# A change to a kernel

A Trainium2 kernel in Tile for eight cores. Each change is traced through the code before it is run; then its result is given, and at the end why.

## The inputs

From the reference program:

~~~python
D_MODEL = 1024
BATCH = 1
SEQ = 256
DEPTH = 2
N_HEADS = 16
HEAD_DIM = D_MODEL // N_HEADS
CONV_WIDTH = 31
D_FF = ((8 * D_MODEL // 3) + 127) // 128 * 128
N_EXPERTS = 8
TOP_K = 2
Q_BLOCK = 128
EPS = 1e-6
N_A_LAYERS = (DEPTH + 1) // 2
N_B_LAYERS = DEPTH - N_A_LAYERS
N_DENSE = (DEPTH + 1) // 2
N_MOE = DEPTH // 2
FORGET_BIAS_MEAN = 2.0
N_MIXERS = 2
N_POOL_LAYERS = (DEPTH + 1) // 2
N_ATTN_LAYERS = DEPTH // 2
POOL_WINDOWS = (2, 4, 8, 16)
N_POOL_GROUPS = len(POOL_WINDOWS)
POOL_GC = D_MODEL // N_POOL_GROUPS
HEAD_DIM_2 = 64
N_HEADS_2 = D_MODEL // HEAD_DIM_2
N_KV_HEADS = 4
N_GROUPS = N_HEADS_2 // N_KV_HEADS
WINDOW = 128
BLOCK = 128
QKV_DIM = (N_HEADS_2 + 2 * N_KV_HEADS) * HEAD_DIM_2
D_FF_2 = 2816
CONV_W = 3
RMS_EPS = 1e-6
_drawn_inputs = setup_float32
def setup_float32(seed=0):
    out = dict(first_inputs(seed))
    for name, value in second_inputs(seed + 1).items():
        if name != "x":
            out[name + "_2"] = value
    return out
def setup_float32(seed=0):
    import zlib
    import numpy as np
    out = dict(_drawn_inputs(seed))
    spreads = {}
    factors = {'pool_b_2': 2.817, 'attn_b_qkv_2': 4.136, 'ffn_conv_b_2': 3.291}
    for name, (base, spread) in spreads.items():
        noise = np.random.default_rng([zlib.crc32(name.encode()), seed]).standard_normal(out[name].shape)
        drawn = base * np.exp(spread * noise) if base else spread * noise
        out[name] = jnp.asarray(drawn.astype(out[name].dtype))
    for name, factor in factors.items():
        out[name] = (out[name] * factor).astype(out[name].dtype)
    return out
def setup_inputs():
    return {k: jnp.asarray(v).astype(jnp.bfloat16) for k, v in setup_float32(0).items()}
~~~

## The kernel

This version passes the check below. Parts that the changes do not touch are left out, as marked.

~~~python
import numpy as np
import ml_dtypes
import concourse.bass as bass
import concourse.tile as tile
from concourse import mybir
A = mybir.AluOpType
AF = mybir.ActivationFunctionType
ET = mybir.EngineType
BF = mybir.dt.bfloat16
F32 = mybir.dt.float32
I32 = mybir.dt.int32
ALL = ("core_a", "core_b", "hbm")
# ... lines 13 to 27 left out
def _consts():
# ... lines 29 to 33 left out
    ones = np.ones((128, 128))
    cb = np.concatenate([eye, mean, sel, tri, ones], 1).astype(ml_dtypes.bfloat16)
    iota = np.broadcast_to(np.arange(1, 257)[None, :], (128, 256))
# ... lines 37 to 41 left out
    cf = np.concatenate([iota, causal, mprev, caus, dprev, dcur], 1).astype(ml_dtypes.bfloat16)
    pc = np.zeros((8, 140), np.float32)
    for c in range(8):
        for w, win in enumerate((2, 4, 8, 16)):
            t = 32 * c + np.arange(32)
            pc[c, w * 32:(w + 1) * 32] = 1.0 / np.minimum(t + 1, win)
        for h in range(2):
            pc[c, 128 + h] = np.exp2(np.float32(-0.5 * (2 * c + h + 1)))
        pc[c, 130 + c] = 1.0
    return cb, cf, pc
def kernel(tc, ins, outs):
# ... lines 53 to 57 left out
    cf_d = nc.inline_tensor(cf_np, name="cft")
    pc_d = nc.inline_tensor(pc_np, name="pct")
    pid = nc.sync.partition_id()
    V, S, T = nc.vector, nc.scalar, nc.tensor
# ... lines 62 to 64 left out
    with (
        tc.sbuf_pool(name="wp", bufs=1) as wp,
        tc.sbuf_pool(name="cp", bufs=1) as cp,
# ... lines 68 to 71 left out
    ):
        def wt(shape, name):
            return wp.tile(shape, BF, name=name, tag="w", bufs=WB)
        def ps(shape, dt=F32, name="ps"):
            return pp.tile(shape, dt, name=name, tag="ps")
# ... lines 77 to 85 left out
        pend, W = [], {}
        def item(name, shape, *dmas):
            pend.append((name, shape, dmas))
        def pump(n, after=None):
            for _ in range(n):
                if not pend:
                    return
                name, shape, dmas = pend.pop(0)
                if shape is None:
                    for o, src in dmas:
                        nc.sync.dma_start(out=o, in_=src)
                    continue
                t = wt(shape, name)
                W[name] = t
                for f, src in dmas:
                    d = nc.sync.dma_start(out=f(t), in_=src)
                    if after is not None:
                        tc.add_manual_dep(d.ins, after.ins.name, SYNC, reason="load window")
                        after = None
        kp = lambda ap: ap.rearrange("(k p) n -> p k n", p=128)
        full = lambda t: t[:]
        cols = lambda a, b: (lambda t: t[:, :, a:b])
# ... lines 108 to 114 stand in the diff
        pc = cp.tile([128, 140], F32, name="pc")
        bfc = cp.tile([128, 2], BF, name="bfc")
        snk = cp.tile([128, 2], BF, name="snk")
        bv = cp.tile([1, 64], BF, name="bv")
        rw = cp.tile([128, 8, 8], BF, name="rw")
        rb = cp.tile([32, 8], BF, name="rb")
        xo = cp.tile([32, 1024], BF, name="xo")
        nc.scalar.dma_start(out=cb[:], in_=cb_d[:, :])
        nc.scalar.dma_start(out=vrA[0:16], in_=r8(ins["mix_norm"]))
        xt = wt([128, 2, 1024], "xt")
        xv = ins["x"][0].rearrange("(b p) d -> p b d", p=128)
        nc.sync.dma_start(out=xt[:, 0], in_=xv[:, 0])
        nc.sync.dma_start(out=xt[:, 1], in_=xv[:, 1])
        nc.sync.dma_start(out=vrA[16:47], in_=ins["conv_w_dw"][0, :, bass.ds(pid * 128, 128)])
        nc.sync.dma_start(out=vrA[47:48], in_=ins["conv_b_dw"][0:1, bass.ds(pid * 128, 128)])
        nc.sync.dma_start(out=vrA[48:50], in_=ins["conv_b_in"][0].rearrange("(h c) -> h c", h=2)[:, bass.ds(pid * 128, 128)])
        wv = kp(ins["conv_w_in"][0])
        item("win", [128, 8, 256], (cols(128, 256), wv[:, :, bass.ds(pid * 128 + 1024, 128)]),
             (cols(0, 128), wv[:, :, bass.ds(pid * 128, 128)]))
        pump(1)
        def small(*dmas):
# ... lines 136 to 156 stand in the diff
                     (lambda t: t[:, :, 1], usrc[:, k0:k0 + n]))
        def ffn_dn_items(name, src):
            item(name + "d0", [128, 2, 1024], (full, kp(src[0:256])))
            item(name + "d1", [96, 1024], (full, src[256:352]))
        def ffn_in(name):
            return [W[f"{name}{k // 3 * 3}"][:, k % 3] for k in range(8)]
# ... lines 163 to 190 stand in the diff
        item("pw", [128, 4, 2, 256], (full, ins["pool_w_2"][0].rearrange("g (k p) d -> p g k d", p=128)))
        def ffn2_items(l):
            w = kp(ins["ffn_w_in_2"][l])
            ffn_items(f"ffb{l}", w[:, :, bass.ds(pid * 352, 352)], w[:, :, bass.ds(pid * 352 + 2816, 352)])
            ffn_dn_items(f"ffb{l}", ins["ffn_w_out_2"][l])
        ffn2_items(0)
        qkv = kp(ins["attn_w_qkv_2"][0])
        item("w2", [128, 8, 256], (cols(0, 128), qkv[:, :, bass.ds(pid * 128, 128)]),
             (cols(128, 192), qkv[:, :, bass.ds(kvs * 64 + 1024, 64)]),
             (cols(192, 256), qkv[:, :, bass.ds(kvs * 64 + 1280, 64)]))
        wv2 = kp(ins["attn_w_o_2"][0])
        for i in range(4):
            item(f"wo2{i}", [128, 2, 1024], (full, wv2[:, 2 * i:2 * i + 2, :]))
        ffn2_items(1)
        def pump_to(last, after=None, n=99):
# ... lines 206 to 212 stand in the diff
        zt_ = cp.tile([128, 512], BF, name="zt")
        V.memset(zt_[:], 0.0)
        V.memset(eps[:], 1e-6)
        up = cp.tile([128, 286], BF, name="up")
        V.memset(up[:, 0:30], 0.0)
        wm = pwm.tile([128, 512], F32, name="wm")
        def warm(n):
            for _ in range(n):
# ... lines 221 to 223 left out
        def bc(col, n):
            return col.unsqueeze(2).to_broadcast([128, 8, n])
# ... lines 226 to 230 left out
        def allgather_feat(h):
            ag = sb.tile([128, 8, 256], BF, name="ag", tag="ag", bufs=1)
            exchange(ag[:].rearrange("p k (r t) -> p k r t", r=8), h[:], repeat="R p k t -> S p k R t")
            return ag
        def send_tok(ys):
            rs = {b: keep([128, 1024], BF, "rc", f"rc{b}") for b in ys}
            with tc.collective(replica_groups=G8, shared_outs=[r[:] for r in rs.values()], sems=len(ys)) as cc:
                inc = {}
                for b, sem in zip(ys, cc.sems):
                    inc[b] = (sem, cc.remote_dma_broadcast_einops(rs[b][:], ys[b][:], remote_sem=sem, sizes=dict(j=16),
                                                                  rearrange="R (S j) f -> S (R j) f"))
                for b in ys:
                    cc.wait_inc(*inc[b], acquire=[rs[b][:]])
            return rs
# ... lines 245 to 250 left out
        def reduce_recv(rs, order=None):
            nb = len(rs)
            q = ps([128, 8, 16 * nb])
            first = None
            for b in rs:
                for ft in range(8):
                    m = T.matmul(q[:, ft, b * 16:(b + 1) * 16], lhsT=rs[b][:, ft * 128:(ft + 1) * 128], rhs=sel16,
# ... lines 258 to 260 left out
        def rstd_of(x, n, nxt=None):
            sq = tmp([128, 8, n], BF, "sq")
            S.activation(sq[:], x, AF.Square)
            q = ps([128, n])
# ... lines 265 to 267 left out
            S.activation(sd[:], q[:], AF.Sqrt, bias=eps[:])
            if nxt is not None:
                nxt()
            rs = tmp([128, n], F32, "rs")
            V.reciprocal(rs[:], sd[:])
            return rs
        def bcr(rs, n):
# ... lines 275 to 281 stand in the diff
                V.tensor_tensor(out=xg[:], in0=x, in1=bc(g, n), op=A.mult)
# ... lines 283 to 289 stand in the diff
        vvA = cp.tile([128, 50], F32, name="vvA")
        st0 = cp.tile([128, 2], F32, name="st0")
        junk = keep([128, 1024], BF, "junk", "rc0")
        junk2 = keep([128, 1024], BF, "junk2", "rc1")
        p_ = ps([128, 50], BF)
        T.transpose(p_[:], vrA[:], ident[0:50, 0:50])
        S.activation(junk[:], xt[:, 0], AF.Square, accum_out=st0[:, 0:1])
        S.copy(vvA[:], p_[:])
        V.scalar_tensor_tensor(out=junk2[:], in0=xt[:, 1], scalar=1.0, in1=xt[:, 1], op0=A.mult, op1=A.mult,
                               accum_out=st0[:, 1:2])
        mixg = [vvA[:, 0:8], vvA[:, 8:16]]
        sd0 = cp.tile([128, 2], F32, name="sd0")
        S.activation(sd0[:], st0[:], AF.Sqrt, scale=1.0 / 1024, bias=eps[:])
        S.preload_act_table(AF.Sigmoid)
        rs0 = cp.tile([128, 2], F32, name="rs0")
        V.reciprocal(rs0[:], sd0[:])
        dia = cp.tile([128, 2, 128], BF, name="dia")
        for b in range(2):
            V.tensor_scalar(out=dia[:, b], in0=ident, scalar1=rs0[:, b:b + 1], scalar2=None, op0=A.mult)
        h0 = sb.tile([128, 8, 256], BF, name="h0", tag="ag", bufs=1)
        win = W["win"]
        pa, pg = ps([128, 256]), ps([128, 256])
# ... lines 312 to 314 left out
        for kt in range(8):
            q = ps([128, 256])
# ... lines 317 to 325 left out
        for kt in range(5, 8):
# ... lines 327 to 329 left out
        wdw = lambda k: vvA[:, 16 + k:17 + k]
        for k in range(9):
            nc.gpsimd.tensor_scalar(out=dg[k], in0=ident, scalar1=wdw(k), scalar2=None, op0=A.mult)
        for k in range(9, 14):
            S.activation(dg[k], ident, AF.Copy, scale=wdw(k))
        for k in range(14, 20):
            V.tensor_scalar(out=dg[k], in0=ident, scalar1=wdw(k), scalar2=None, op0=A.mult)
        sg = tmp([128, 256], F32, "sg", 3)
        S.activation(sg[:], pg[:], AF.Sigmoid, bias=vvA[:, 49:50])
        S.preload_act_table(AF.Sqrt)
        V.scalar_tensor_tensor(out=up[:, 30:286], in0=pa[:], scalar=vvA[:, 48:49], in1=sg[:], op0=A.add, op1=A.mult)
        for k in range(20, 31):
            V.tensor_scalar(out=dg[k], in0=ident, scalar1=wdw(k), scalar2=None, op0=A.mult)
        q = ps([128, 256])
        for k in range(31):
# ... lines 345 to 363 stand in the diff
        x0 = xres()
        V.tensor_tensor(out=x0[:], in0=q[:], in1=bc(bout, 32), op=A.add)
        warm(2)
# ... lines 367 to 373 stand in the diff
        V.tensor_tensor(out=cd[:], in0=cu[:], in1=bcr(mu, 32), op=A.subtract)
        cg = tmp([128, 8, 32], F32, "xg")
        V.tensor_tensor(out=cg[:], in0=cd[:], in1=bc(lng, 32), op=A.mult)
        rs = rstd_of(cd[:], 32, pre(AF.Silu))
        warm(4)
        V.tensor_tensor(out=cg[:], in0=cg[:], in1=bcr(rs, 32), op=A.mult)
        V.tensor_tensor(out=cg[:], in0=cg[:], in1=bc(lnb, 32), op=A.add)
        zt = tmp([128, 8, 32], BF, "hn")
        S.activation(zt[:], cg[:], AF.Silu)
        S.preload_act_table(AF.Sqrt)
        q = ps([128, 8, 32])
        for ft in range(8):
            for kt in range(8):
                T.matmul(q[:, ft], lhsT=W[f"wout{kt // 2}"][:, kt % 2, ft * 128:(ft + 1) * 128], rhs=zt[:, kt],
                         start=kt == 0, stop=kt == 7)
        x1 = xres()
        V.tensor_tensor(out=x1[:], in0=x0[:], in1=q[:], op=A.add)
        dbg("x1", x1)
        FT = ((0, 128), (128, 128), (256, 96))
        perm = lambda ap: ap.rearrange("p (b s j) -> p s b j", b=2, j=16)
        nat = lambda ap: ap.rearrange("p (s b j) -> p s b j", b=2, j=16)
        class Down:
            def __init__(self, dn):
                self.dn, self.q = dn, {}
            def add(self, act, i):
                m = FT[i][1]
                ys = {}
                for b in range(2):
                    for hf in range(2):
                        if i == 0:
                            self.q[b, hf] = ps([128, 512])
                        q = self.q[b, hf]
                        T.matmul(q[:], lhsT=act[0:m, i, b * 128:(b + 1) * 128],
                                 rhs=self.dn[i][0:m, hf * 512:(hf + 1) * 512], start=i == 0, stop=i == 2)
# ... lines 408 to 414 stand in the diff
            act = sb.tile([128, 3, 256], BF, name="act", tag="act", bufs=1)
            D = Down(dn)
# ... lines 417 to 425 stand in the diff
                S.activation(sg[0:m], g[0:m], AF.Silu)
                V.tensor_tensor(out=perm(act[0:m, i]), in0=nat(sg[0:m]), in1=nat(u[0:m]), op=A.mult)
            S.preload_act_table(AF.Sqrt)
# ... lines 429 to 434 stand in the diff
            act = sb.tile([128, 3, 256], BF, name="act", tag="act", bufs=1)
            D = Down(dn)
            fin = None
            def finish(i, m, sg, c):
                V.tensor_tensor(out=perm(act[0:m, i]), in0=nat(sg[0:m]), in1=nat(c[0:m]), op=A.mult)
            for i, (f0, m) in enumerate(FT):
                us, cs = {}, {}
# ... lines 442 to 450 stand in the diff
                                 bias=vv2[0:m, i, 12 + l * 2 + h:13 + l * 2 + h])
                    cs[h] = c
                for h, t in ((1, 1), (1, 0), (0, 1), (0, 0)) if i == 2 else ((1, 1), (0, 1), (1, 0), (0, 0)):
                    o = 2 - t
                    V.scalar_tensor_tensor(out=cs[h][0:m, o:256], in0=us[h][0:m, 0:256 - o],
                                           scalar=vv2[0:m, i, l * 6 + t * 2 + h:l * 6 + t * 2 + h + 1],
                                           in1=cs[h][0:m, o:256], op0=A.mult, op1=A.add)
                sg = tmp([128, 256], F32, "sgf", 3)
                S.activation(sg[0:m], cs[1][0:m], AF.Silu)
                if fin is not None:
                    finish(*fin)
                fin = (i, m, sg, cs[0])
            finish(*fin)
            S.preload_act_table(AF.Sqrt)
# ... lines 465 to 481 stand in the diff
        for kt in range(8):
# ... lines 483 to 492 stand in the diff
            for kt in range(8):
                T.matmul(q[:], lhsT=lhs(kt), rhs=ag[:, kt], start=kt == 0, stop=kt == 7)
            return q
        UN = ((0, 0), (0, 1), (1, 0), (1, 1))
        def attend(src, mins, v, sinks):
            mx, p, pn = {}, {}, {}
            for h, qb in UN:
                n = 128 * (qb + 1)
                m_ = tmp([128, 4], F32, "mx", 4)
                s_in = src(h, qb, m_[:, 0:1])
# ... lines 503 to 507 left out
            po = ps([128, 256])
            pTs, ptps = {}, {}
            def weigh(h):
                pT = tmp([128, 3, 128], BF, "pT", 2)
                ptp = ps([128, 3, 128], BF)
                for qb in range(2):
                    n = 128 * (qb + 1)
                    m_, pp_ = mx[h, qb], p[h, qb]
                    if sinks is not None:
                        V.tensor_tensor(out=m_[:, 2:3], in0=m_[:, 2:3], in1=m_[:, 3:4], op=A.add)
# ... lines 518 to 520 left out
                    for kb in range(qb + 1):
                        T.transpose(ptp[:, qb + kb], pn[:, kb * 128:(kb + 1) * 128], ident)
                pTs[h], ptps[h] = pT, ptp
            def mix(h):
                hs = slice(h * 64, h * 64 + 64)
                pT, ptp = pTs[h], ptps[h]
                V.tensor_copy(pT[:, 0:1], ptp[:, 0:1])
                S.copy(pT[:, 1:3], ptp[:, 1:3])
                T.matmul(po[hs, 0:128], lhsT=v(h, 0), rhs=pT[:, 0], start=True, stop=True)
                T.matmul(po[hs, 128:256], lhsT=v(h, 0), rhs=pT[:, 1], start=True, stop=False)
                T.matmul(po[hs, 128:256], lhsT=v(h, 1), rhs=pT[:, 2], start=False, stop=True)
            weigh(0)
            weigh(1)
# ... lines 534 to 559 stand in the diff
        S.activation(ls[:, 1], ls[:, 1], AF.Exp, scale=-1.0)
        S.activation(ls[:, 1], ls[:, 1], AF.Ln, bias=1.0)
        v1 = keep([128, 2, 128], BF, "v", "v")
        V.tensor_copy(v1[:, 0], qv[:, 0, 0:128])
        S.copy(v1[:, 1], qv[:, 1, 0:128])
        qT = keep([128, 256], BF, "qT", "qT")
        kT = keep([128, 256], BF, "kT", "kT")
        q = proj(lambda kt: wq[:, kt])
        S.mul(qT[:], q[:], -0.125)
        V.scalar_tensor_tensor(out=ls[:, 0], in0=ls[:, 0], scalar=0.0, in1=ls[:, 1], op0=A.min, op1=A.subtract)
        hl = tmp([128, 2, 2, 2], BF, "hl", 1)
        V.tensor_copy(hl[:, 0], ls[:, 0])
        V.tensor_tensor(out=hl[:, 1], in0=ls[:, 0], in1=hl[:, 0], op=A.subtract)
        q = proj(lambda kt: wkv[:, kt, 130:258])
        V.tensor_copy(kT[:], q[:])
        triw = cb[:, 272:528]
        sc = {}
        for h, qb in UN:
            n = 128 * (qb + 1)
            q = ps([128, n])
# ... lines 580 to 583 left out
                    T.matmul(q[:, 128:256], lhsT=hl[:, part, 1, h:h + 1].to_broadcast([128, 128]), rhs=triw[:, 0:128],
                             start=False, stop=False)
            T.matmul(q[:, n - 128:n], lhsT=ident, rhs=cf[:, 384:512], start=False, stop=False)
            sc[h, qb] = q
        for h, qb in UN:
            hs = slice(h * 64, h * 64 + 64)
            T.matmul(sc[h, qb][:], lhsT=qT[hs, qb * 128:(qb + 1) * 128], rhs=kT[hs, 0:128 * (qb + 1)], start=False,
                     stop=True)
# ... lines 592 to 602 stand in the diff
        for kt in range(8):
            m = T.matmul(pl[:], lhsT=hf[:, kt], rhs=rwf[:, kt], start=kt == 0, stop=kt == 7)
        lg = tmp([32, 8], F32, "lg", 1)
        V.tensor_tensor(out=lg[:], in0=pl[:], in1=rb[:], op=A.add)
        m8 = tmp([32, 8], F32, "m8", 1)
        V.max(m8[:], lg[:])
        nm = tmp([32, 3], F32, "nm", 1)
        V.tensor_scalar(out=nm[:, 0:1], in0=m8[:, 0:1], scalar1=-1.0, scalar2=None, op0=A.mult)
        eg = tmp([32, 8], F32, "eg", 1)
        S.activation(eg[:], lg[:], AF.Exp, bias=nm[:, 0:1])
        S.preload_act_table(AF.Silu)
        hb = tmp([128, 8, 32], BF, "hn")
        V.tensor_copy(hb[:], hf[:])
        ptk = ps([32, 1024], BF)
        for kt in range(8):
            T.transpose(ptk[:, kt * 128:(kt + 1) * 128], hb[:, kt], ident)
        gt = tmp([32, 8], F32, "gt", 1)
        V.scalar_tensor_tensor(out=gt[:], in0=lg[:], scalar=m8[:, 1:2], in1=eg[:], op0=A.is_ge, op1=A.mult,
                               accum_out=nm[:, 1:2])
        V.reciprocal(nm[:, 2:3], nm[:, 1:2])
        V.tensor_scalar(out=gt[:], in0=gt[:], scalar1=nm[:, 2:3], scalar2=None, op0=A.mult)
        gall = sb.tile([128, 2, 8], F32, name="gall", tag="gall", bufs=1)
        exchange(gall[:], gt[:], sizes=dict(b=2, j=16), repeat="R (b j) f -> S (R j) b f")
        xh = tmp([128, 8, 16], BF, "xh", 1)
# ... lines 627 to 633 stand in the diff
            i0 = cc.remote_dma_broadcast_einops(hall[:], htk[:], remote_sem=cc.sems[0], sizes=dict(b=2, j=16),
                                                repeat="R (b j) f -> S (R j) b f")
            i1 = cc.remote_dma_broadcast_einops(xha[:], xh[:].rearrange("p k t -> p (k t)"), remote_sem=cc.sems[1],
                                                repeat="R p f -> S p R f")
            cc.wait_inc(cc.sems[0], i0, acquire=[hall[:]])
            cc.wait_inc(cc.sems[1], i1, acquire=[xha[:]])
        ge = tmp([128, 2], F32, "ge", 1)
        gm = tmp([128, 8], F32, "gm", 2)
        for b in range(2):
            V.tensor_tensor_reduce(out=gm[:], in0=gall[:, b], in1=pc[:, 130:138], scale=1.0, scalar=0.0, op0=A.mult,
                                   op1=A.add, accum_out=ge[:, b:b + 1])
# ... lines 645 to 652 stand in the diff
        warm(5)
        cnt = tmp([1, 1], I32, "cnt", 1)
        V.tensor_copy(cnt[:], pq[0:1, 2:3])
        pos = tmp([128, 2], F32, "pos", 1)
        V.tensor_tensor(out=pos[:], in0=pq[:, 0:2], in1=mk[:], op=A.mult)
        def select(base):
            sel = keep([128, 2, NS], BF, "sel", "sel", 2)
            sgw = keep([128, 2, NS], BF, "sgw", "sgw", 2)
            for b in range(2):
                V.tensor_scalar(out=sel[:, b], in0=cf[:, base:base + NS], scalar1=pos[:, b:b + 1], scalar2=None,
                                op0=A.is_equal)
            for b in range(2):
                V.tensor_scalar(out=sgw[:, b], in0=cf[:, base:base + NS], scalar1=pos[:, b:b + 1],
                                scalar2=ge[:, b:b + 1], op0=A.is_equal, op1=A.mult)
            return sel, sgw
        def gather(sel):
            hx = keep([128, 8, NS], BF, "hx", "ag")
            for half in range(2):
                q = ps([128, 4, NS])
                for i in range(4):
                    ft = half * 4 + i
                    for b in range(2):
                        T.matmul(q[:, i], lhsT=hall[:, b, ft * 128:(ft + 1) * 128], rhs=sel[:, b], start=b == 0, stop=b == 1)
                if half == 0:
                    V.tensor_copy(hx[:, 0:4], q[:])
                else:
                    S.copy(hx[:, 4:8], q[:])
            return hx
        def spread(sgw, st):
            q = ps([NS, 2, 128], BF)
            for b in range(2):
                T.transpose(q[:, b], sgw[:, b], ident)
# ... lines 685 to 687 left out
        def expert(hx, yx, gu, dn):
            axs = [keep([128, 11, NS], BF, "ax0", "ax", 2), keep([128, 11, NS], BF, "ax1", "ax", 2)]
            ax = [axs[i // 11][:, i % 11] for i in range(22)]
            for ft in range(22):
                g, u = ps([128, NS]), ps([128, NS])
                o = (ft % 2) * 128
                if ft % 2 == 0:
                    wgc, wuc = gu(ft // 2)
# ... lines 696 to 700 left out
                S.activation(sg[:], g[:], AF.Silu)
                V.tensor_tensor(out=ax[ft], in0=sg[:], in1=u[:], op=A.mult)
                between(ft)
            yq = [ps([NS, 512]), ps([NS, 512])]
            for ft in range(22):
                if ft % 2 == 0:
                    wdc = dn(ft // 2)
                for hf_ in range(2):
                    T.matmul(yq[hf_][:], lhsT=ax[ft], rhs=wdc[:, ft % 2, hf_ * 512:(hf_ + 1) * 512],
                             start=ft == 0, stop=ft == 21)
            pre_ = []
            for b, hf_ in SO[:4]:
                q = ps([128, 512])
# ... lines 714 to 716 left out
            S.copy(yx[:, 512:1024], yq[1][:])
# ... lines 718 to 725 left out
        with tc.If(nreg > NS):
# ... lines 727 to 730 left out
            with tc.For_i(0, 22) as i_:
                tg = ov([128, 2, 8, 128], "og")
                td = keep([128, 1024], BF, "od", "ys0")
                nc.sync.dma_start(out=tg[:, 0], in_=gsrc[:, :, bass.ds(i_ * 128, 128)])
                nc.sync.dma_start(out=tg[:, 1], in_=usrc[:, :, bass.ds(i_ * 128, 128)])
                nc.sync.dma_start(out=td[:], in_=ins["moe_w_down"][0, 0][bass.ds(i_ * 128, 128), :])
                g, u = ps([128, NS]), ps([128, NS])
# ... lines 738 to 742 left out
                S.activation(sg[:], g[:], AF.Silu)
                a_ = tmp([128, NS], BF, "axo", 2)
                V.tensor_tensor(out=a_[:], in0=sg[:], in1=u[:], op=A.mult)
                for hf_ in range(2):
                    q = ps([NS, 512])
                    T.matmul(q[:], lhsT=a_[:], rhs=td[:, hf_ * 512:(hf_ + 1) * 512], start=True, stop=True)
                    sl = slice(hf_ * 512, (hf_ + 1) * 512)
                    V.tensor_tensor(out=yacc[:, sl], in0=yacc[:, sl], in1=q[:], op=A.add)
# ... lines 751 to 753 left out
        def gu_m(c):
            if c:
                pump_to("ffb0d1", None, 2)
            return W.pop(f"mg{c}"), W.pop(f"mu{c}")
        def dn_m(c):
            if c:
                pump_to("ffb0d1", None, 1)
            return W.pop(f"md{c}")
        st = keep([NS, 3, 128], BF, "st", "st")
        yx = keep([NS, 1024], BF, "yx", "hall")
        gm_ = cp.tile([128, 8], F32, name="gm_")
        pbs = cp.tile([128, 8], F32, name="pbs")
        f2 = cp.tile([128, 8], F32, name="f2")
        g2m = cp.tile([128, 8, 128], BF, name="g2m")
        eps2 = cp.tile([128, 1], F32, name="eps2")
        hsel = tmp([128, 128], F32, "hsel", 1)
        def between(ft):
            if ft == 0:
                spread(sgw, st)
            elif ft == 2:
                V.tensor_tensor(out=gm_[:], in0=fing, in1=nmix[0], op=A.mult)
                V.tensor_tensor(out=pbs[:], in0=plb, in1=plsc, op=A.mult)
                V.tensor_tensor(out=f2[:], in0=fing, in1=fing, op=A.mult)
                V.memset(eps2[:], 1e-12)
                V.memset(hsel[:], 0.0)
            elif 3 <= ft < 11:
                V.tensor_scalar(out=g2m[:, ft - 3], in0=onesM, scalar1=f2[:, ft - 3:ft - 2], scalar2=None, op0=A.mult)
            elif 11 <= ft < 18:
                r = ft - 11
                V.scalar_tensor_tensor(out=hsel[:], in0=xha[:, r], scalar=pc[:, 131 + r:132 + r], in1=hsel[:],
                                       op0=A.mult, op1=A.add)
# ... lines 785 to 787 left out
        for b in (2, 0, 1):
            y = ytile(b)
            for hf_ in range(2):
                sl = slice(hf_ * 512, (hf_ + 1) * 512)
                if pre_:
                    q = pre_.pop(0)
                else:
                    q = ps([128, 512])
# ... lines 796 to 799 left out
                else:
                    S.copy(y[:, sl], q[:])
# ... lines 802 to 804 left out
        xe = cp.tile([128, 8, 48], F32, name="xe")
        V.tensor_tensor(out=xe[:, :, 0:16], in0=hsel[:].rearrange("p (k t) -> p k t", t=16), in1=q[:, :, 32:48], op=A.add)
        V.tensor_tensor(out=xe[:, :, 16:48], in0=x3[:], in1=q[:, :, 0:32], op=A.add)
# ... lines 808 to 811 left out
        V.tensor_tensor(out=hh[:], in0=xe[:], in1=bc(gm_[:], 48), op=A.mult)
        xb = tmp([128, 8, 32], F32, "xb", 1)
        V.tensor_tensor(out=xb[:], in0=xe[:, :, 16:48], in1=bc(fing, 32), op=A.mult)
        q = ps([128, 96])
        for kt in range(8):
            T.matmul(q[:, 0:48], lhsT=onesM, rhs=sq2[:, kt], start=kt == 0, stop=kt == 7)
        for kt in range(8):
# ... lines 819 to 822 left out
        V.scalar_tensor_tensor(out=m2[:], in0=m1[:], scalar=1e-6, in1=q[:, 48:96], op0=A.mult, op1=A.add)
# ... lines 824 to 829 left out
        V.tensor_tensor(out=hh[:], in0=hh[:], in1=bcr(rr, 48), op=A.mult)
        r1_ = tmp([128, 32], F32, "r1", 1)
        V.reciprocal(r1_[:], sd1[:])
        nc.gpsimd.tensor_tensor(out=xb[:], in0=xb[:], in1=bcr(r1_, 32), op=A.mult)
        nc.gpsimd.tensor_tensor(out=xb[:], in0=xb[:], in1=bc(pbs[:], 32), op=A.add)
        s_ = tmp([128, 8, 48], F32, "s_")
        V.tensor_tensor(out=s_[:, :, 1:48], in0=hh[:, :, 1:48], in1=hh[:, :, 0:47], op=A.add)
        s4 = tmp([128, 6, 48], F32, "s4", 1)
        V.tensor_tensor(out=s4[:, :, 3:48], in0=s_[:, 2:8, 3:48], in1=s_[:, 2:8, 1:46], op=A.add)
        s8 = tmp([128, 4, 48], F32, "s8", 1)
        V.tensor_tensor(out=s8[:, :, 7:48], in0=s4[:, 2:6, 7:48], in1=s4[:, 2:6, 3:44], op=A.add)
        s16 = tmp([128, 2, 48], F32, "s16", 1)
        V.tensor_tensor(out=s16[:, :, 16:48], in0=s8[:, 2:4, 16:48], in1=s8[:, 2:4, 8:40], op=A.add)
        pm = tmp([128, 8, 32], F32, "pm", 1)
        for g, src in enumerate((s_[:, 0:2, 16:48], s4[:, 0:2, 16:48], s8[:, 0:2, 16:48], s16[:, :, 16:48])):
            V.tensor_tensor(out=pm[:, 2 * g:2 * g + 2], in0=src,
                            in1=pc[:, g * 32:(g + 1) * 32].unsqueeze(1).to_broadcast([128, 2, 32]), op=A.mult)
        pb = tmp([128, 8, 32], BF, "pb", 1)
        V.tensor_tensor(out=pb[:], in0=pm[:], in1=hh[:, :, 16:48], op=A.subtract)
        q = ps([128, 8, 32])
        pw = W["pw"]
        for g in range(4):
            for dt in range(2):
                for kt in range(2):
                    T.matmul(q[:, 2 * g + dt], lhsT=pw[:, g, kt, dt * 128:(dt + 1) * 128], rhs=pb[:, 2 * g + kt],
                             start=kt == 0, stop=kt == 1)
        yy = tmp([128, 8, 32], F32, "yy", 1)
        V.tensor_tensor(out=yy[:], in0=q[:], in1=bc(plsc, 32), op=A.mult)
# ... lines 858 to 864 stand in the diff
        V.tensor_scalar(out=sk[:], in0=snk[:], scalar1=-1.0, scalar2=None, op0=A.mult)
        bms2 = []
        for h in range(2):
            bm = tmp([128, 384], F32, "bm", 2)
            V.scalar_tensor_tensor(out=bm[:, 128:384], in0=cf[:, 768:1024], scalar=pc[:, 128 + h:129 + h],
# ... lines 870 to 876 stand in the diff
        ag = allgather_feat(norm(x5[:], 32, nmix[1], nxt=pre(AF.Exp)))
        warm(9)
        qT = keep([128, 256], BF, "qT", "qT")
        kT = keep([128, 256], BF, "kT", "kT")
        w2 = W["w2"]
        q = proj(lambda kt: w2[:, kt, 0:128])
        S.activation(qT[:], q[:], AF.Identity, scale=-0.125, bias=b8[:])
        q = ps([128, 256])
# ... lines 885 to 892 stand in the diff
            sc2[h, qb] = ps([128, 128 * (qb + 1)])
            T.matmul(sc2[h, qb][:], lhsT=qT[hs, qb * 128:(qb + 1) * 128], rhs=kT[hs, 0:128 * (qb + 1)], start=True,
                     stop=True)
        v2 = keep([128, 2, 64], BF, "v", "v")
        for tb in range(2):
            q = ps([128, 64])
            for kt in range(8):
                T.matmul(q[:], lhsT=ag[:, kt, tb * 128:(tb + 1) * 128], rhs=w2[:, kt, 192:256], start=kt == 0, stop=False)
            T.matmul(q[:], lhsT=ones[0:1, :], rhs=bv[:], start=False, stop=True)
            S.copy(v2[:, tb], q[:])
        def src2(h, qb, m_):
            n = 128 * (qb + 1)
            t = tmp([128, 256], F32, "s", 2)
            V.tensor_tensor_reduce(out=t[:, 0:n], in0=sc2[h, qb][:], in1=bms2[h][qb], scale=1.0, scalar=sk[:, h:h + 1],
# ... lines 907 to 913 stand in the diff
        rs_ = ffn_conv(ag, ffn_in("ffb1"), ffn_dn("ffb1"), 1)
        q, m = reduce_recv(rs_)
        x7 = add_res(x6, q)
        dbg("x7", x7)
        hb = norm(x7[:], 32, nfg)
        warm(2)
        ptk = ps([32, 1024], BF)
        for kt in range(8):
            T.transpose(ptk[:, kt * 128:(kt + 1) * 128], hb[:, kt], ident)
        htk = keep([32, 1024], BF, "htk", "ys0")
        V.tensor_copy(htk[:, 0:512], ptk[:, 0:512])
        S.copy(htk[:, 512:1024], ptk[:, 512:1024])
        fall = sb.tile([128, 2, 1024], BF, name="fall", tag="hall", bufs=1)
        exchange(fall[:], htk[:], sizes=dict(b=2, j=16), repeat="R (b j) f -> S (R j) b f")
# ... lines 928 to 930 left out
~~~

## The check

Each version is built for the chip and then run in the instruction-level simulator with its race detector on. The run must end, and the outputs must be finite and agree with the reference within bounds. A version can fail by a data race, a semaphore race, a deadlock, NaN or inf, wrong values, a read of memory that it has not written, or a refusal by the build. The simulator fills memory that was never written with NaN and refuses most reads of bytes that still belong to an earlier tile. Tile gives a tile its slot at its first write; tiles of one tag take their slots in the order in which the code first writes them, while other ready work may be reordered; a deadlock over slots is found when the kernel is built.

## Change 1, to the kernel above

~~~diff
--- before.py
+++ after.py
@@ -108,7 +108,8 @@
         r8 = lambda ap: ap.rearrange("l (k p) -> (l k) p", p=128)
         r1 = lambda ap: ap.rearrange("(k p) -> k p", p=128)
         vrA = cp.tile([50, 128], BF, name="vrA")
-        vr = cp.tile([114, 128], BF, name="vr")
+        vr = cp.tile([48, 128], BF, name="vr")
+        vrC = cp.tile([74, 128], BF, name="vrC")
         vc = cp.tile([16, 352], BF, name="vc")
         cb = cp.tile([128, 528], BF, name="cb")
         cf = cp.tile([128, 1024], BF, name="cf")
@@ -136,21 +137,33 @@
             pend.append((None, None, dmas))
         kvs = pid // 2
         wv = kp(ins["conv_w_out"][0])
+        abq = ins["attn_b_qkv_2"]
+        queue = [(xo[:], ins["x"][0, bass.ds(pid * 32, 32), :]), (vr[16:24], r8(ins["conv_ln_g"])),
+                 (vr[24:32], r8(ins["conv_ln_b"])), (vr[32:40], r8(ins["conv_b_out"])), (vr[0:16], r8(ins["ffn_norm"])),
+                 (vr[40:48], r1(ins["kv_norm"])),
+                 (bfc[:], ins["b_f"][bass.ds(pid * 2, 2)].unsqueeze(0).broadcast_to([128, 2])),
+                 (cf[:, 256:512], cf_d[:, 256:512]),
+                 (rw[:], ins["router_w"][0].rearrange("(k p) e -> p k e", p=128)),
+                 (rb[:], ins["router_b"][0:1, :].broadcast_to([32, 8])),
+                 (pc[:], pc_d[bass.ds(pid, 1), :].broadcast_to([128, 140])),
+                 (cf[:, 0:256], cf_d[:, 0:256]),
+                 (vrC[0:8], r1(ins["final_norm"])), (vrC[8:16], ins["pool_b_2"][0].rearrange("g (k p) -> (g k) p", p=128)),
+                 (vrC[16:24], r8(ins["pool_scale_2"])), (vrC[24:40], r8(ins["norm_mix_2"])),
+                 (vrC[40:56], r8(ins["norm_ffn_2"])), (vrC[56:64], r1(ins["norm_f_2"])),
+                 (vrC[64:65], abq[0:1, bass.ds(pid * 128, 128)]),
+                 (vrC[65:66, 0:64], abq[0:1, bass.ds(kvs * 64 + 1024, 64)]),
+                 (vrC[65:66, 64:128], abq[0:1, bass.ds(kvs * 64 + 1024, 64)]),
+                 (vc[0:12], ins["ffn_conv_w_2"].rearrange("l t (h c) -> (l t h) c", h=2)[:, bass.ds(pid * 352, 352)]),
+                 (vc[12:16], ins["ffn_conv_b_2"].rearrange("l (h c) -> (l h) c", h=2)[:, bass.ds(pid * 352, 352)]),
+                 (cf[:, 512:1024], cf_d[:, 512:1024]),
+                 (snk[:], ins["attn_sinks_2"][0:1, bass.ds(pid * 2, 2)].broadcast_to([128, 2])),
+                 (bv[:], abq[0:1, bass.ds(kvs * 64 + 1280, 64)])]
+        def some(n):
+            for _ in range(min(n, len(queue))):
+                small(queue.pop(0))
         for i in range(4):
             item(f"wout{i}", [128, 2, 1024], (full, wv[:, 2 * i:2 * i + 2, :]))
-            if i == 0:
-                small((xo[:], ins["x"][0, bass.ds(pid * 32, 32), :]), (vr[0:16], r8(ins["ffn_norm"])),
-                      (vr[16:24], r8(ins["conv_ln_g"])), (vr[24:32], r8(ins["conv_ln_b"])),
-                      (vr[32:40], r8(ins["conv_b_out"])))
-            if i == 1:
-                small((vr[40:48], r1(ins["kv_norm"])), (vr[48:56], r1(ins["final_norm"])),
-                      (vr[56:64], ins["pool_b_2"][0].rearrange("g (k p) -> (g k) p", p=128)),
-                      (vr[64:72], r8(ins["pool_scale_2"])), (vr[72:88], r8(ins["norm_mix_2"])))
-            if i == 2:
-                small((vr[88:104], r8(ins["norm_ffn_2"])), (vr[104:112], r1(ins["norm_f_2"])),
-                      (vr[112:113], ins["attn_b_qkv_2"][0:1, bass.ds(pid * 128, 128)]),
-                      (vr[113:114, 0:64], ins["attn_b_qkv_2"][0:1, bass.ds(kvs * 64 + 1024, 64)]),
-                      (vr[113:114, 64:128], ins["attn_b_qkv_2"][0:1, bass.ds(kvs * 64 + 1024, 64)]))
+            some(2 if i < 3 else 0)
         def ffn_items(name, gsrc, usrc):
             for (k0, n) in ((0, 3), (3, 3), (6, 2)):
                 item(f"{name}{k0}", [128, n, 2, 352], (lambda t: t[:, :, 0], gsrc[:, k0:k0 + n]),
@@ -163,28 +176,22 @@
         def ffn_dn(name):
             return [W[name + "d0"][:, 0], W[name + "d0"][:, 1], W[name + "d1"][:]]
         ffn_items("ffa", kp(ins["ffn_w_gate"][0]), kp(ins["ffn_w_up"][0]))
-        small((vc[0:12], ins["ffn_conv_w_2"].rearrange("l t (h c) -> (l t h) c", h=2)[:, bass.ds(pid * 352, 352)]),
-              (vc[12:16], ins["ffn_conv_b_2"].rearrange("l (h c) -> (l h) c", h=2)[:, bass.ds(pid * 352, 352)]),
-              (pc[:], pc_d[bass.ds(pid, 1), :].broadcast_to([128, 140])),
-              (bfc[:], ins["b_f"][bass.ds(pid * 2, 2)].unsqueeze(0).broadcast_to([128, 2])))
-        small((snk[:], ins["attn_sinks_2"][0:1, bass.ds(pid * 2, 2)].broadcast_to([128, 2])),
-              (bv[:], ins["attn_b_qkv_2"][0:1, bass.ds(kvs * 64 + 1280, 64)]),
-              (rw[:], ins["router_w"][0].rearrange("(k p) e -> p k e", p=128)),
-              (rb[:], ins["router_b"][0:1, :].broadcast_to([32, 8])))
         ffn_dn_items("ffa", ins["ffn_w_down"][0])
         kvf = kp(ins["w_kvf"])
         item("wkv", [128, 8, 258], (cols(0, 128), kvf[:, :, bass.ds(pid * 128 + 1024, 128)]),
              (cols(128, 130), kvf[:, :, bass.ds(pid * 2 + 2048, 2)]),
              (cols(130, 258), kvf[:, :, bass.ds(pid * 128, 128)]))
         item("wq", [128, 8, 128], (full, kp(ins["w_q"][0])[:, :, bass.ds(pid * 128, 128)]))
-        small((cf[:], cf_d[:, :]))
+        some(2)
         wv1 = kp(ins["w_o"][0])
         for i in range(4):
             item(f"wo{i}", [128, 2, 1024], (full, wv1[:, 2 * i:2 * i + 2, :]))
+            some(1)
         gsrc, usrc = kp(ins["moe_w_gate"][0, 0]), kp(ins["moe_w_up"][0, 0])
         for c in range(11):
             item(f"mg{c}", [128, 8, 256], (full, gsrc[:, :, c * 256:(c + 1) * 256]))
             item(f"mu{c}", [128, 8, 256], (full, usrc[:, :, c * 256:(c + 1) * 256]))
+            some(2)
         dsrc = kp(ins["moe_w_down"][0, 0])
         for c in range(11):
             item(f"md{c}", [128, 2, 1024], (full, dsrc[:, 2 * c:2 * c + 2, :]))
@@ -206,7 +213,7 @@
             while n and pend and any(p[0] == last for p in pend):
                 pump(1, after)
                 n -= 1
-        pump(12)
+        pump_to("ffa6")
         ident, onesM, sel16 = cb[:, 0:128], cb[:, 128:256], cb[:, 256:272]
         tri, ones = cb[:, 272:400], cb[:, 400:528]
         eps = cp.tile([128, 1], F32, name="eps")
@@ -275,7 +282,7 @@
             return rs[:].unsqueeze(1).to_broadcast([128, 8, n])
         def pre(f):
             return lambda: S.preload_act_table(f)
-        def norm(x, n, g, dt=BF, nxt=None):
+        def norm(x, n, g, dt=BF, nxt=None, load=None):
             src = x
             if g is not None:
                 xg = tmp([128, 8, n], F32, "xg")
@@ -283,7 +290,9 @@
                 src = xg[:]
             rs = rstd_of(x, n, nxt)
             h = tmp([128, 8, n], dt, "hn")
-            V.tensor_tensor(out=h[:], in0=src, in1=bcr(rs, n), op=A.mult)
+            m = V.tensor_tensor(out=h[:], in0=src, in1=bcr(rs, n), op=A.mult)
+            if load:
+                pump_to(load, m)
             return h
         def xres():
             return sb.tile([128, 8, 32], F32, name="xr", tag="xr", bufs=2)
@@ -345,19 +354,21 @@
             T.matmul(q[:], lhsT=dg[k], rhs=up[:, k:k + 256], start=k == 0, stop=k == 30)
         ct = tmp([128, 256], BF, "ct")
         S.activation(ct[:, 0:128], q[:, 0:128], AF.Identity, bias=vvA[:, 47:48])
-        V.tensor_scalar(out=ct[:, 128:256], in0=q[:, 128:256], scalar1=vvA[:, 47:48], scalar2=None, op0=A.add)
+        m = V.tensor_scalar(out=ct[:, 128:256], in0=q[:, 128:256], scalar1=vvA[:, 47:48], scalar2=None, op0=A.add)
         cu = a2a_feat(ct)
-        vv = cp.tile([128, 114], F32, name="vv")
+        pump_to("wo1", m)
+        vv = cp.tile([128, 48], F32, name="vv")
+        vvC = cp.tile([128, 66], F32, name="vvC")
         vv2 = cp.tile([128, 3, 16], F32, name="vv2")
-        p_ = ps([128, 114], BF)
-        T.transpose(p_[:], vr[:], ident[0:114, 0:114])
+        p_ = ps([128, 48], BF)
+        T.transpose(p_[:], vr[:], ident[0:48, 0:48])
         V.tensor_copy(vv[:], p_[:])
         ffng = [vv[:, 0:8], vv[:, 8:16]]
         lng, lnb, bout, kvg = vv[:, 16:24], vv[:, 24:32], vv[:, 32:40], vv[:, 40:48]
-        fing, plb, plsc = vv[:, 48:56], vv[:, 56:64], vv[:, 64:72]
-        nmix = [vv[:, 72:80], vv[:, 80:88]]
-        nffn = [vv[:, 88:96], vv[:, 96:104]]
-        nfg = vv[:, 104:112]
+        fing, plb, plsc = vvC[:, 0:8], vvC[:, 8:16], vvC[:, 16:24]
+        nmix = [vvC[:, 24:32], vvC[:, 32:40]]
+        nffn = [vvC[:, 40:48], vvC[:, 48:56]]
+        nfg = vvC[:, 56:64]
         q = ps([128, 8, 32], BF)
         for kt in range(8):
             T.transpose(q[:, kt], xo[:, kt * 128:(kt + 1) * 128], ident[0:32, 0:32])
@@ -367,7 +378,6 @@
         q = ps([128, 32])
         for kt in range(8):
             m = T.matmul(q[:], lhsT=onesM, rhs=cu[:, kt], start=kt == 0, stop=kt == 7)
-        pump_to("wkv", m)
         cd = tmp([128, 8, 32], F32, "cd", 1)
         mu = tmp([128, 32], F32, "mu")
         V.tensor_copy(mu[:], q[:])
@@ -408,7 +418,7 @@
                     if i == 2:
                         y = ytile(b)
                         V.tensor_copy(y[:, 0:512], self.q[b, 0][:])
-                        S.copy(y[:, 512:1024], self.q[b, 1][:])
+                        self.last = S.copy(y[:, 512:1024], self.q[b, 1][:])
                         ys[b] = y
                 return ys
         def ffn_dense(ag, w_in, dn):
@@ -417,9 +427,7 @@
             for i, (f0, m) in enumerate(FT):
                 g, u = ps([128, 256]), ps([128, 256])
                 for kt in range(8):
-                    mm = T.matmul(g[0:m], lhsT=w_in[kt][:, 0, f0:f0 + m], rhs=ag[:, kt], start=kt == 0, stop=kt == 7)
-                    if i == 0 and kt == 0:
-                        pump_to("mg0", mm)
+                    T.matmul(g[0:m], lhsT=w_in[kt][:, 0, f0:f0 + m], rhs=ag[:, kt], start=kt == 0, stop=kt == 7)
                 for kt in range(8):
                     T.matmul(u[0:m], lhsT=w_in[kt][:, 1, f0:f0 + m], rhs=ag[:, kt], start=kt == 0, stop=kt == 7)
                 sg = tmp([128, 256], F32, "sg", 3)
@@ -429,6 +437,7 @@
             for i in range(3):
                 ys = D.add(act, i)
             rs = send_tok(ys)
+            pump_to("mu2", D.last)
             warm(6)
             return rs
         def ffn_conv(ag, w_in, dn, l):
@@ -442,9 +451,7 @@
                 for h in (1, 0):
                     u = ps([128, 256])
                     for kt in range(8):
-                        mm = T.matmul(u[0:m], lhsT=w_in[kt][:, h, f0:f0 + m], rhs=ag[:, kt], start=kt == 0, stop=kt == 7)
-                        if i == 0 and h == 1 and kt == 0:
-                            pump_to("ffb10", mm)
+                        T.matmul(u[0:m], lhsT=w_in[kt][:, h, f0:f0 + m], rhs=ag[:, kt], start=kt == 0, stop=kt == 7)
                     us[h] = u
                     c = tmp([128, 256], F32, "cc", 4)
                     S.activation(c[0:m], u[0:m], AF.Identity, scale=vv2[0:m, i, l * 6 + 4 + h:l * 6 + 5 + h],
@@ -465,17 +472,15 @@
             for i in range(3):
                 ys = D.add(act, i)
             rs = send_tok(ys)
+            if l == 0:
+                pump_to("ffb10", D.last)
             warm(6)
             return rs
         def add_res(x, q):
             xn_ = xres()
             V.tensor_tensor(out=xn_[:], in0=x[:], in1=q[:], op=A.add)
             return xn_
-        ag = allgather_feat(norm(x1[:], 32, ffng[0], nxt=pre(AF.Silu)))
-        for i, (f0, m) in enumerate(FT):
-            p_ = ps([128, 16], BF)
-            T.transpose(p_[0:m], vc[:, f0:f0 + m], ident[0:16, 0:16])
-            V.tensor_copy(vv2[0:m, i], p_[0:m])
+        ag = allgather_feat(norm(x1[:], 32, ffng[0], nxt=pre(AF.Silu), load="mu1"))
         warm(8)
         rs_ = ffn_dense(ag, ffn_in("ffa"), ffn_dn("ffa"))
         wkv, wq = W["wkv"], W["wq"]
@@ -483,10 +488,9 @@
             V.tensor_scalar(out=wkv[:, kt], in0=wkv[:, kt], scalar1=kvg[:, kt:kt + 1], scalar2=None, op0=A.mult)
             V.tensor_scalar(out=wq[:, kt], in0=wq[:, kt], scalar1=mixg[1][:, kt:kt + 1], scalar2=None, op0=A.mult)
         q, m = reduce_recv(rs_)
-        pump_to("mu0", m)
         x2 = add_res(x1, q)
         dbg("x2", x2)
-        ag = allgather_feat(norm(x2[:], 32, None, nxt=lambda: S.preload_act_table_set("natural_log_exp_and_others")))
+        ag = allgather_feat(norm(x2[:], 32, None, nxt=lambda: S.preload_act_table_set("natural_log_exp_and_others"), load="mu5"))
         warm(9)
         def proj(lhs):
             q = ps([128, 256])
@@ -534,26 +538,25 @@
             mix(0)
             mix(1)
             return po
-        def out_proj(po, x, name):
+        def out_proj(po, x, name, load):
             S.preload_act_table(AF.Sqrt)
             oT = tmp([128, 256], BF, "oT", 1)
             V.tensor_copy(oT[:, 0:128], po[:, 0:128])
-            S.copy(oT[:, 128:256], po[:, 128:256])
+            m = S.copy(oT[:, 128:256], po[:, 128:256])
             ot = a2a_feat(oT)
+            pump_to(load, m)
             warm(4)
             q = ps([128, 8, 32])
             for ft in range(8):
                 for kt in range(8):
-                    m = T.matmul(q[:, ft], lhsT=W[f"{name}{kt // 2}"][:, kt % 2, ft * 128:(ft + 1) * 128], rhs=ot[:, kt],
-                                 start=kt == 0, stop=kt == 7)
-            return add_res(x, q), m
+                    T.matmul(q[:, ft], lhsT=W[f"{name}{kt // 2}"][:, kt % 2, ft * 128:(ft + 1) * 128], rhs=ot[:, kt],
+                             start=kt == 0, stop=kt == 7)
+            return add_res(x, q)
         qv = ps([128, 2, 130])
         for tb in range(2):
             for kt in range(8):
-                m = T.matmul(qv[:, tb], lhsT=ag[:, kt, tb * 128:(tb + 1) * 128], rhs=wkv[:, kt, 0:130], start=kt == 0,
-                             stop=kt == 7)
-                if tb == 0 and kt == 0:
-                    pump_to("mg4", m)
+                T.matmul(qv[:, tb], lhsT=ag[:, kt, tb * 128:(tb + 1) * 128], rhs=wkv[:, kt, 0:130], start=kt == 0,
+                         stop=kt == 7)
         ls = tmp([128, 4, 2, 2], F32, "ls", 1)
         V.tensor_tensor(out=ls[:, 0], in0=qv[:, :, 128:130], in1=bfc[:].unsqueeze(1).to_broadcast([128, 2, 2]), op=A.add)
         V.scalar_tensor_tensor(out=ls[:, 1], in0=ls[:, 0], scalar=-1.0, in1=ls[:, 0], op0=A.mult, op1=A.max)
@@ -592,11 +595,17 @@
         def src1(h, qb, m_):
             V.tensor_reduce(out=m_, in_=sc[h, qb][:], op=A.min, axis=mybir.AxisListType.X)
             return sc[h, qb][:]
+        p_ = ps([128, 66], BF)
+        T.transpose(p_[:], vrC[0:66], ident[0:66, 0:66])
+        V.tensor_copy(vvC[:], p_[:])
+        for i, (f0, m) in enumerate(FT):
+            p_ = ps([128, 16], BF)
+            T.transpose(p_[0:m], vc[:, f0:f0 + m], ident[0:16, 0:16])
+            V.tensor_copy(vv2[0:m, i], p_[0:m])
         po = attend(src1, None, lambda h, tb: v1[:, tb, h * 64:h * 64 + 64], None)
         rwf = cp.tile([128, 8, 8], F32, name="rwf")
-        x3, m = out_proj(po, x2, "wo")
+        x3 = out_proj(po, x2, "wo", "mu7")
         V.tensor_copy(rwf[:], rw[:])
-        pump_to("mu4", m)
         dbg("x3", x3)
         hf = norm(x3[:], 32, ffng[1], F32, nxt=pre(AF.Exp))
         pl = ps([32, 8])
@@ -627,7 +636,8 @@
         V.tensor_copy(xh[:], x3[:, :, 16:32])
         htk = keep([32, 1024], BF, "htk", "ys0")
         V.tensor_copy(htk[:, 0:512], ptk[:, 0:512])
-        S.copy(htk[:, 512:1024], ptk[:, 512:1024])
+        m = S.copy(htk[:, 512:1024], ptk[:, 512:1024])
+        pump_to("md4", m)
         hall = sb.tile([128, 2, 1024], BF, name="hall", tag="hall", bufs=1)
         xha = keep([128, 8, 128], BF, "xha", "xha")
         with tc.collective(replica_groups=G8, shared_outs=[hall[:], xha[:]], sems=2) as cc:
@@ -645,8 +655,7 @@
         mk = tmp([128, 2], BF, "mk", 1)
         V.tensor_scalar(out=mk[:], in0=ge[:], scalar1=0.0, scalar2=None, op0=A.is_gt)
         pq = ps([128, 4])
-        m = T.matmul(pq[:, 2:3], lhsT=ones, rhs=mk[:, 0:1], start=True, stop=False)
-        pump_to("md1", m)
+        T.matmul(pq[:, 2:3], lhsT=ones, rhs=mk[:, 0:1], start=True, stop=False)
         T.matmul(pq[:, 2:3], lhsT=ones, rhs=mk[:, 1:2], start=False, stop=True)
         T.matmul(pq[:, 0:2], lhsT=tri, rhs=mk[:], start=True, stop=False)
         T.matmul(pq[:, 1:2], lhsT=ones, rhs=mk[:, 0:1], start=False, stop=True)
@@ -858,7 +867,7 @@
         x4 = xres()
         V.tensor_tensor(out=x4[:], in0=xb[:], in1=yy[:], op=A.add)
         dbg("x4", x4)
-        ag = allgather_feat(norm(x4[:], 32, nffn[0], nxt=pre(AF.Silu)))
+        ag = allgather_feat(norm(x4[:], 32, nffn[0], nxt=pre(AF.Silu), load="wo23"))
         warm(9)
         rs_ = ffn_conv(ag, ffn_in("ffb0"), ffn_dn("ffb0"), 0)
         sk = cp.tile([128, 2], F32, name="sk")
@@ -870,7 +879,7 @@
                                    in1=cf[:, 512:768], op0=A.mult, op1=A.add)
             bms2.append((bm[:, 256:384], bm[:, 128:384]))
         b8 = tmp([128, 1], F32, "b8", 1)
-        V.tensor_scalar(out=b8[:], in0=vv[:, 112:113], scalar1=-0.125, scalar2=None, op0=A.mult)
+        V.tensor_scalar(out=b8[:], in0=vvC[:, 64:65], scalar1=-0.125, scalar2=None, op0=A.mult)
         q, m = reduce_recv(rs_)
         x5 = add_res(x4, q)
         dbg("x5", x5)
@@ -885,8 +894,7 @@
         for hs in (slice(0, 64), slice(64, 128)):
             for kt in range(8):
                 m = T.matmul(q[hs], lhsT=w2[:, kt, 128:192], rhs=ag[:, kt], start=kt == 0, stop=kt == 7)
-        pump_to("ffb1d1", m)
-        V.tensor_scalar(out=kT[:], in0=q[:], scalar1=vv[:, 113:114], scalar2=None, op0=A.add)
+        V.tensor_scalar(out=kT[:], in0=q[:], scalar1=vvC[:, 65:66], scalar2=None, op0=A.add)
         sc2 = {}
         for h, qb in UN:
             hs = slice(h * 64, h * 64 + 64)
@@ -907,7 +915,7 @@
                                    op0=A.add, op1=A.min, accum_out=m_)
             return t[:, 0:n]
         po = attend(src2, None, lambda h, tb: v2[:, tb], sk)
-        x6, m = out_proj(po, x5, "wo2")
+        x6 = out_proj(po, x5, "wo2", "ffb1d1")
         dbg("x6", x6)
         ag = allgather_feat(norm(x6[:], 32, nffn[1], nxt=pre(AF.Silu)))
         warm(9)
~~~

### Trace

1. The hunks, in diff order.
- `vr` shrinks from 114 to 48 rows; a new `vrC` `[74,128]` in pool `cp`.
- One `queue` list of small DMAs, fed into `pend` by `some(n)`; the old `small(...)` groups go, including those for `vc`, `pc`, `bfc`, `snk`, `bv`, `rw`, `rb` and `cf`.
- `some(1)` after each `wo{i}`, `some(2)` after each `mg`/`mu` pair.
- `pump(12)` becomes `pump_to("ffa6")`.
- `norm` gains `load`; its last multiply anchors a pump.
- After the conv: `pump_to("wo1", m)`; `vv` has 48 columns, a new `vvC` has 66; gain slices renamed; the pump to `wkv` removed.
- `Down.last`; pumps in `ffn_dense` and `ffn_conv` move behind `D.last`.
- The `vc` transposes leave the place after the first `allgather_feat`; `load="mu1"`.
- The pump to `mu0` goes; `load="mu5"` on the x2 norm; the pump to `mg4` goes.
- `out_proj` takes `load`, pumps after its copy and returns one value.
- The `vrC` and `vc` transposes now stand just before `attend(src1...)`.
- Pumps to `mu7` (inside `out_proj`) and `md4` replace those to `mu4` and `md1`; `load="wo23"`; `b8` and `kT` read `vvC`; `ffb1d1` moves into the second `out_proj`.

2. Number the queue. 1 `xo`; 2 `vr[16:24]`; 3 `vr[24:32]`; 4 `vr[32:40]`; 5 `vr[0:16]`; 6 `vr[40:48]`; 7 `bfc`; 8 `cf[:,256:512]`; 9 `rw`; 10 `rb`; 11 `pc`; 12 `cf[:,0:256]`; 13 `vrC[0:8]`; 14 `vrC[8:16]`; 15 `vrC[16:24]`; 16 `vrC[24:40]`; 17 `vrC[40:56]`; 18 `vrC[56:64]`; 19 `vrC[64:65]`; 20 and 21 the two halves of row 65; 22 `vc[0:12]`; 23 `vc[12:16]`; 24 `cf[:,512:1024]`; 25 `snk`; 26 `bv`. `small(queue.pop(0))` passes one pair, so each entry is its own `pend` item with shape None.

3. Placement in `pend`. `some(2 if i < 3 else 0)` places 1,2 after `wout0`, 3,4 after `wout1`, 5,6 after `wout2`. `some(2)` after `wq` places 7,8. The `wo` loop places 9, 10, 11, 12 after `wo0` to `wo3`. The expert loop: c=0 places 13,14 after `mu0`; c=1 15,16; c=2 17,18; c=3 19,20; c=4 21,22 after `mu4`; c=5 23,24 after `mu5`; c=6 25,26 after `mu6`. That is 6+2+4+14 = 26, so every entry is queued.

4. What each pump issues. The loop is `while n and pend and any(p[0] == last for p in pend): pump(1, after)`. It ends once `last` is popped, so small items behind `last` stay in `pend`.
- `pump_to("ffa6")`: entries 1 to 6.
- `pump_to("wo1", m)`: 7, 8, 9, with `ffad0`, `ffad1`, `wkv`, `wq`, `wo0`, `wo1`.
- `load="mu1"`: 10 to 14.
- `pump_to("mu2", D.last)`: 15, 16.
- `load="mu5"`: 17, 18 behind `mu2`, 19, 20 behind `mu3`, 21, 22 behind `mu4`, then `mg5`, `mu5`. Entry 23 remains.
- `pump_to("mu7", m)`: 23 to 26.

5. Is `vr` complete at its transpose? Rows 0:16, 16:24, 24:32, 32:40, 40:48 come from entries 2 to 6, all issued before the conv. `ident[0:48, 0:48]` matches 48 partitions and the output is `[128, 48]` BF. `T.transpose(p_[:], vr[:], ident[0:48, 0:48])` closes it.

6. Is `vrC` complete at `T.transpose(p_[:], vrC[0:66], ident[0:66, 0:66])`? Rows 0:66 come from 13 to 21, the last of them ahead of `mg5`. Rows 66:74 are never written, but the slice excludes them. `vvC` has 66 columns. The renamed slices are consistent: `fing` 0:8, `plb` 8:16, `plsc` 16:24, `nmix` 24:40, `nffn` 40:56, `nfg` 56:64, then 64 and 65 for the biases. placeholder Closed.

7. Is `vc` complete at its new place? The reader, just before `po = attend(src1, ...)`, is `T.transpose(p_[0:m], vc[:, f0:f0 + m], ident[0:16, 0:16])`. It takes all 16 partitions, with f0 = 0, 128, 256. Rows 0:12 are written by entry 22, issued ahead of `mg5` by `load="mu5"`. Rows 12:16 are entry 23, `(vc[12:16], ins["ffn_conv_b_2"]...)`, which sits behind `mu5`.
Does any pump run between the x2 norm and the transposes? The `mg4` pump inside the `qv` loop is deleted; the printed lines of `proj`, `ls`, `hl`, the scores and `src1` hold none. The next is in `out_proj(po, x2, "wo", "mu7")`, after `attend`. So the write to rows 12:16 is traced after the read. Dependencies follow the traced order: the DMA becomes a later writer that waits for the reader. No order makes the read see it.

8. Could other data be in those four rows? `vc` is a `cp` tile with one buffer and no printed memset; its other writer is entry 22, rows 0:12. In the old code both `vc` DMAs were in one `small` group inside the first twelve pumps. Now PE reads never-written bytes of partitions 12 to 15 at i=0, 256 bytes in each. The simulator has NaN there. The result would go to `vv2[0:m, i]`, whose columns 12 to 15 are the bias of `ffn_conv`, `bias=vv2[0:m, i, 12 + l * 2 + h:...]`. Were the read not itself stopped, NaN would reach the second half of the network.

9. Remaining small tensors. `bfc` (7) precedes `ls`. `cf[:,384:512]` (8) precedes the scores. `rw` (9) and `rb` (10) precede the router. `pc` (11) and `cf[:,0:256]` (12) precede the selection. `cf[:,512:1024]`, `snk` and `bv` are out by `mu7`, before `bm`, `sk` and `v2`. Only entry 23 is late.

10. Weight names. `wkv`, `wq` exist before `wkv, wq = W["wkv"], W["wq"]`. `mg0` to `mg10` and `md0` to `md4` exist before `expert`. `gu_m` at c=1 pumps `md5`, `md6`; by c=10 the 12 items up to `ffb0d1` are out. `w2` and `wo20..3` come with `load="wo23"`, `ffb10` after `D.last`, the rest of `ffb1` with the second `out_proj`. No key is missing.

11. Slots of tag `w`. `WB` is in left-out lines. At `md4`, 22 + 5 = 27 loads can be outstanding, against 24 for the old `md1`. If slots are short, `md` loads wait for `mg0`, which the expert matmuls release; those do not read `md2` or later, but they come behind the `tc.If`, whose body has `nc.sync` loads of its own. The printed lines do not settle whether a cycle closes.

12. PSUM for the moved transposes. Four score tiles are live; each `p_` is freed by its `V.tensor_copy` and needs nothing from `attend`. The Trainium skill's PSUM page allows VectorE to read bf16 from PSUM, and `vvC` and `vv2` are in SBUF. No collision is added by the printed lines, since each copy follows its transpose through the tile.

13. Weighing. The certain fault is the transpose of `vc` with rows 12:16 unwritten, because `load="mu5"` stops one item before their DMA. It holds on every schedule. NaN further on is its consequence, and slot pressure is only possible. The forecast is a read of never-written memory at the first `vc` transpose before layer 1's attention.

Verdict before the run: it reads memory that it has not written, or goes out of bounds (chance of passing: 3 in 100).

### Result

The version produced NaN or inf.

~~~text
concourse.bass_interp.WorkerFailure: Worker process crashed during simulation: 1 (exit code 1), 2 (exit code 1), 3 (exit code 1), 4 (exit code 1), 5 (exit code 1), 6 (exit code 1), 7 (exit code 1), 8 (exit code 1)
Worker 1 raised bass_rust.NonfiniteError: ps_785 has 512 nan elements, 25%
(The other workers' errors are in this exception's `raised`, and on stderr.)
~~~

## Trying a fix

Steps 7 and 8 found it: `ps_785` is the `[128, 16]` `p_` of the first `vc` transpose. Its 2048 elements hold 512 NaN, 25%, which is columns 12 to 15 over 128 partitions. One queue entry more must precede `mu5`.

~~~diff
--- before.py
+++ after.py
@@ -183,5 +183,5 @@
              (cols(130, 258), kvf[:, :, bass.ds(pid * 128, 128)]))
         item("wq", [128, 8, 128], (full, kp(ins["w_q"][0])[:, :, bass.ds(pid * 128, 128)]))
-        some(2)
+        some(3)
         wv1 = kp(ins["w_o"][0])
         for i in range(4):
~~~

Entries 7 to 9 now follow `wq`, 10 to 13 follow the `wo` tiles, and 22 and 23 follow `mu4`, so `load="mu5"` issues all of `vc` before its transposes. The last entry, 26, follows `mu6`, ahead of `mu7`. Weight order and slots stay the same. The failed run had already built, which counts against a slot deadlock. What remains is a later fault that the NaN stop hid. Chance of passing: 90 in 100.

The patched version passed the check.

The run confirms that issuing entry 23 ahead of the `vc` transposes removes the fault, and no second one showed; the patched version was not run on a chip. The patch cures it. It changes only the spacing of the small loads: entry 9 now follows `wq`, and entries 10 to 13 and the odd ones from 15 to 25 stand one `wo` tile or one `mg`/`mu` pair earlier.

"One queue entry more must precede `mu5`" is too strong: the transposes could also move behind the `mu7` pump, or entry 23 trade places with entry 9, `rw`, which is first read after that pump. "The first `vc` transpose" is likely, but i = 1 has the same shape.

## Why change 1 failed

The deciding rule comes from the check: the simulator fills memory that was never written with NaN, and here the read by the transpose was not refused. The order comes from the code: a DMA traced after a read becomes a later writer and cannot supply it. Before the change, both `vc` DMAs stood in one `small` group within `pump(12)`.

On a chip the printed code shows harm, not a mere checker objection: `vv2` is filled once, so its `ffn_conv` bias columns would hold whatever lay in SBUF (not run).

The trace in hindsight. The cause was forecast rightly, though it was announced as a read of never-written memory, and the checker reported its NaN. Step 7 decided it, on the counts of steps 2 to 4, which recount correctly.

Step 13 forecasts the wrong kind of report, with NaN only further on: the report was of NaN, and already at the transpose's own PSUM output. Step 8's condition "Were the read not itself stopped" is settled: it was not stopped.

Step 11 left slot pressure open because `WB` is left out. The patched version keeps the same order of `w` loads and the same pump targets, and passed, so that doubt is closed for the build and simulator. Its 27 against 24 recounts correctly.

To carry over. When small loads are spread through a shared load queue, write down the last entry each pump issues and check that every part of a tile that an instruction reads is issued before that instruction in the code.
